# A change to a kernel

A Trainium2 kernel in Tile for eight cores. Each change is traced through the code before it is run; then its result is given, and at the end why.

## The inputs

From the reference program:

~~~python
D_MODEL = 1024
BATCH = 1
SEQ = 2048
DEPTH = 1
HG_HEADS = 8
HG_DK = 128
HG_DV = D_MODEL // HG_HEADS
HG_CHUNK = 64
RET_HEADS = 8
RET_DV = D_MODEL // RET_HEADS
RET_DK = RET_DV // 2
RET_CHUNK = 128
ROPE_BASE = 10000.0
EPS = 1e-6
HG_Q = HG_HEADS * HG_DK
HG_V = HG_HEADS * HG_DV
RET_Q = RET_HEADS * RET_DK
RET_V = RET_HEADS * RET_DV
SPLITS = [HG_Q, HG_Q, HG_V, HG_V, RET_Q, RET_Q, RET_V, RET_V, D_MODEL, D_MODEL]
D_IN = sum(SPLITS)
kernel_name = "hybrid_hgrn2_retention_gated_block"
_drawn_inputs = setup_float32
def setup_float32(seed: int = 0) -> dict:
    key = jax.random.key(0)
    ks = jax.random.split(key, 12)
    f32 = jnp.float32
    x = jax.random.normal(ks[0], (BATCH, SEQ, D_MODEL), f32)
    c = jax.random.normal(ks[1], (BATCH, D_MODEL), f32)
    norm_g = 1.0 + 0.05 * jax.random.normal(ks[2], (DEPTH, D_MODEL), f32)
    w_ada = 0.5 * D_MODEL ** -0.5 * jax.random.normal(ks[3], (DEPTH, D_MODEL, 3 * D_MODEL), f32)
    b_ada = 0.02 * jax.random.normal(ks[4], (DEPTH, 3 * D_MODEL), f32)
    w_in = D_MODEL ** -0.5 * jax.random.normal(ks[5], (DEPTH, D_MODEL, D_IN), f32)
    hg_lb_logits = 0.5 * jax.random.normal(ks[6], (DEPTH + 1, HG_Q), f32)
    hg_norm_g = 1.0 + 0.05 * jax.random.normal(ks[7], (DEPTH, HG_V), f32)
    ret_norm_g = 1.0 + 0.05 * jax.random.normal(ks[8], (DEPTH, RET_V), f32)
    w_out = D_MODEL ** -0.5 * jax.random.normal(ks[9], (DEPTH, D_MODEL, D_MODEL), f32)
    final_g = 1.0 + 0.05 * jax.random.normal(ks[10], (D_MODEL,), f32)
    return {"x": x, "c": c, "norm_g": norm_g, "w_ada": w_ada, "b_ada": b_ada,
            "w_in": w_in, "hg_lb_logits": hg_lb_logits, "hg_norm_g": hg_norm_g,
            "ret_norm_g": ret_norm_g, "w_out": w_out, "final_g": final_g}
def setup_float32(seed=0):
    import zlib
    import numpy as np
    out = dict(_drawn_inputs(seed))
    spreads = {}
    factors = {'norm_g': 4.096, 'b_ada': 3.833, 'hg_lb_logits': 8.0, 'hg_norm_g': 8.0, 'ret_norm_g': 8.0}
    for name, (base, spread) in spreads.items():
        noise = np.random.default_rng([zlib.crc32(name.encode()), seed]).standard_normal(out[name].shape)
        drawn = base * np.exp(spread * noise) if base else spread * noise
        out[name] = __import__('jax').numpy.asarray(drawn.astype(out[name].dtype))
    for name, factor in factors.items():
        out[name] = (out[name] * factor).astype(out[name].dtype)
    return out
def setup_inputs():
    return {k: jnp.asarray(v).astype(jnp.bfloat16) for k, v in setup_float32(0).items()}
~~~

## The kernel

This version passes the check below.

~~~python
import numpy as np
import ml_dtypes
import concourse.bass as bass
from concourse import mybir
BF = mybir.dt.bfloat16
F32 = mybir.dt.float32
U16 = mybir.dt.uint16
A = mybir.AluOpType
AF = mybir.ActivationFunctionType
D, L, P = 1024, 2048, 128
NB, CB = 4, 4
EPS = 1e-6
GROUP = [list(range(8))]
LEVELS = (1, 2, 4, 8, 16, 32, 64)
def input_shard_spec():
    return {"c": (None, ("core_a", "core_b", "hbm")), "w_ada": (None, ("core_a", "core_b", "hbm"), None)}
def _tables():
    pos = np.arange(L, dtype=np.float64)
    inv = 1.0 / (10000.0 ** np.linspace(0.0, 1.0, 32))
    ang = pos[:, None] * inv[None, :]
    cs = np.stack([np.cos(ang), np.sin(ang)])
    cs = cs.reshape(2, 16, P, 32).transpose(2, 0, 1, 3)
    rot = np.zeros((8, P, 2, 16, 2, 32))
    gam = np.zeros((8, P, 1), np.float32)
    i = np.arange(P, dtype=np.float64)
    for h in range(8):
        g = 1.0 - 2.0 ** (-5.0 - h)
        rot[h, :, :, :, 0, :] = cs * (g ** (i + 1))[:, None, None, None]
        rot[h, :, :, :, 1, :] = cs * (g ** -(i + 1) * 64.0 ** -0.5)[:, None, None, None]
        gam[h] = g ** 128
    s = np.arange(P)[:, None]
    masks = np.zeros((P, 7 * 64 + P + P), np.uint16)
    for li, c in enumerate(LEVELS):
        t = np.array([u for u in range(P) if (u // c) % 2 == 1])[None, :]
        masks[:, li * 64:(li + 1) * 64] = (s // (2 * c) == t // (2 * c)) & ((s // c) % 2 == 0)
    masks[:, 448:448 + P] = np.eye(P)
    masks[:, 448 + P:] = s <= np.arange(P)[None, :]
    return (rot.reshape(8, P, 2048).astype(ml_dtypes.bfloat16), gam, masks,
            np.eye(P).astype(ml_dtypes.bfloat16))
def kernel(tc, ins, outs):
    nc = tc.nc
    ET = mybir.EngineType
    with tc.manual_schedule(engines={ET.PE, ET.DVE, ET.Activation, ET.Pool, ET.SP}):
        _kernel(tc, nc, ins, outs[0])
def _kernel(tc, nc, ins, out):
    V, S, G, T = nc.vector, nc.scalar, nc.gpsimd, nc.tensor
    rot_np, gam_np, mask_np, eye_np = _tables()
    rot_d = nc.inline_tensor(rot_np, name="rot_tab")
    gam_d = nc.inline_tensor(gam_np, name="gam_tab")
    mask_d = nc.inline_tensor(mask_np, name="mask_tab")
    eye_d = nc.inline_tensor(eye_np, name="eye_tab")
    with tc.sbuf_pool(name="const", bufs=1) as cp, \
            tc.sbuf_pool(name="work", bufs=2) as wp, \
            tc.psum_pool(name="psum", bufs=2) as pp:
        def ptile(tag, shape=(P, 512), dt=F32, bufs=2):
            return pp.tile(list(shape), dt, tag=tag, name=tag, bufs=bufs)
        def const(name, shape, dt=BF):
            return cp.tile(list(shape), dt, name=name)
        eye = const("eye", [P, P])
        rows = const("rows", [34, P])
        xt = [const(f"xt{j}", [P, D]) for j in range(2)]
        wada = const("wada", [P, 3 * D])
        W = const("W", [P, 8, 1152])
        wout = const("wout", [P, 8, D])
        rot = const("rot", [P, 2, 16, 64])
        gam = const("gam", [P, 1], F32)
        masks = const("masks", [P, 704], U16)
        gnrm = const("gnrm", [P, 2, P])
        fing = const("fing", [P, D])
        mhalf = const("mhalf", [P, 16], F32)
        ones = const("ones", [P, P])
        warm = const("warm", [P, 512])
        mall = const("mall", [P, 8, 16], F32)
        gall = const("gall", [P, 8, 8], F32)
        hTp = [const(f"hTp{j}", [P, 2, 8, 8, 64]) for j in range(2)]
        hT = [hTp[b // 2][:, b % 2] for b in range(NB)]
        mrecv = [const(f"mrecv{j}", [P, 8, P]) for j in range(2)]
        orecv = [const(f"orecv{j}", [P, 8, D]) for j in range(2)]
        csl32 = const("csl32", [P, 3], F32)
        csl = const("csl", [P, 1])
        ccol = const("ccol", [P, 1])
        S.dma_start(out=ccol[:], in_=ins["c"].rearrange("o p -> p o"))
        S.dma_start(out=wada[:, 0:2048], in_=ins["w_ada"][0, :, 0:2048])
        pid = nc.sync.partition_id()
        SP = nc.sync
        def load_x(j, h):
            SP.dma_start(out=xt[j][64 * h:64 * h + 64, :],
                         in_=ins["x"][0, bass.ds(pid * 64 + 512 * (2 * j + h), 64), :])
        wi = ins["w_in"][0].rearrange("(k p) n -> p k n", p=P)
        def loadw(dst, src, n):
            SP.dma_start(out=W[:, :, dst:dst + n], in_=wi[:, :, bass.ds(pid * n + src, n)])
        def hold(ap):
            V.memset(ap, 0.0)
        load_x(0, 0)
        load_x(0, 1)
        SP.dma_start(out=eye[:], in_=eye_d[:, :])
        loadw(128, 1024, 128)
        SP.dma_start(out=rows[0:24, :], in_=ins["b_ada"].rearrange("o (k p) -> (o k) p", p=P))
        SP.dma_start(out=rows[24:32, :], in_=ins["norm_g"].rearrange("o (k p) -> (o k) p", p=P))
        SP.dma_start(out=rows[32:34, :], in_=ins["hg_lb_logits"][:, bass.ds(pid * 128, 128)])
        loadw(0, 0, 128)
        loadw(256, 2048, 128)
        V.memset(warm[:], 0.0)
        V.memset(mhalf[:], -0.5)
        V.memset(ones[:], 1.0)
        S.activation(csl32[:, 2:3], mhalf[:, 0:1], AF.Sigmoid)
        def dummy(n):
            pw = ptile("st", bufs=1)
            for _ in range(n):
                T.matmul(pw[:], ones[:], warm[:], start=True, stop=True)
        dummy(6)
        S.activation(csl32[:, 0:1], ccol[:], AF.Sigmoid)
        V.tensor_tensor(csl[:], ccol[:], csl32[:, 0:1], A.mult)
        mpart = const("mpart", [P, 24], F32)
        amod = const("amod", [P, 24], F32)
        gate = const("gate", [P, D])
        snd = [const(f"snd{b}", [P, 8, 64]) for b in range(NB)]
        xsq = const("xsq", [P, D])
        xn = [const(f"xn{j}", [P, D]) for j in range(2)]
        xr = const("xr", [P, 4], F32)
        pt = ptile("tr", (P, 1024), BF, 1)
        cc_box = tc.collective(replica_groups=GROUP, sems=14, stream="all",
                               shared_outs=[mall[:], gall[:]] + hT + [t[:] for t in mrecv] + [t[:] for t in orecv])
        cc = cc_box.__enter__()
        def bcast(i, dst, src, pat, kw="repeat"):
            inc = cc.remote_dma_broadcast_einops(dst, src, remote_sem=cc.sems[i], **{kw: pat})
            cc.wait_inc(cc.sems[i], inc, acquire=[dst])
        RP, HP, AP_ = "R p f -> S p R f", "R p k f -> S p k R f", "R p S f -> S p R f"
        pm = ptile("proj")
        for n in range(16):
            T.matmul(pm[:, n:n + 1], wada[:, 128 * n:128 * n + 128], csl[:], start=True, stop=True)
        V.tensor_copy(mpart[:, 0:16], pm[:, 0:16])
        dummy(5)
        bcast(0, mall[:], mpart[:, 0:16], RP)
        def xnorm(j):
            S.activation(xsq[:], xt[j][:], AF.Square, accum_out=xr[:, j:j + 1])
            V.tensor_scalar(xr[:, j:j + 1], xr[:, j:j + 1], 1.0 / D, EPS, A.mult, A.add)
            G.tensor_tensor(xr[:, 2 + j:3 + j], xr[:, j:j + 1], mhalf[:, 0:1], A.pow)
            V.tensor_scalar(xn[j][:], xt[j][:], xr[:, 2 + j:3 + j], None, A.mult)
        def xtrans(j):
            px = ptile("lev", (P, 1024), BF)
            for k in range(8):
                T.transpose(px[:, 128 * k:128 * k + 128], xn[j][:, 128 * k:128 * k + 128], eye[:])
            return px[:].rearrange("p (k h i) -> p k h i", k=8, h=2)
        xnorm(0)
        px0 = xtrans(0)
        V.tensor_copy(snd[0][:, 0:4], px0[:, 0:4, 0, :])
        bcast(1, hT[0][:, 0:4], snd[0][:, 0:4], HP)
        S.copy(snd[0][:, 4:8], px0[:, 4:8, 0, :])
        bcast(2, hT[0][:, 4:8], snd[0][:, 4:8], HP)
        S.copy(snd[1][:], px0[:, :, 1, :])
        hold(W[0:1, 0, 384:385])
        loadw(384, 4096, 64)
        loadw(448, 4608, 64)
        loadw(512, 5120, 128)
        SP.dma_start(out=masks[:], in_=mask_d[:, :])
        load_x(1, 0)
        load_x(1, 1)
        T.transpose(pt[:, 0:34], rows[:], eye[0:34, 0:34])
        cols = const("cols", [P, 34], F32)
        V.tensor_copy(cols[:], pt[:, 0:34])
        lb = const("lb", [P, 4], F32)
        V.tensor_tensor(lb[:, 0:1], cols[:, 32:33], cols[:, 33:34], A.subtract)
        S.activation(lb[:, 1:2], lb[:, 0:1], AF.Sigmoid)
        S.activation(lb[:, 2:3], lb[:, 0:1], AF.Sigmoid, scale=-1.0)
        V.tensor_scalar(lb[:, 3:4], lb[:, 2:3], -1.0, None, A.mult)
        V.tensor_reduce(amod[:, 0:16], mall[:].rearrange("p r f -> p f r"), mybir.AxisListType.X, A.add)
        V.tensor_tensor(amod[:, 0:16], amod[:, 0:16], cols[:, 0:16], A.add)
        V.scalar_tensor_tensor(amod[:, 8:16], amod[:, 8:16], 1.0, cols[:, 24:32], A.add, A.mult)
        dummy(8)
        Asb = [const(f"Asb{i}", [P, CB, P]) for i in range(2)]
        qkr = [const(f"qkr{i}", [P, CB, 192]) for i in range(2)]
        for i in range(2):
            V.memset(Asb[i][:], 0.0)
            V.memset(qkr[i][:], 0.0)
        ofin = [const(f"ofin{j}", [P, D]) for j in range(2)]
        st = [dict() for _ in range(NB)]
        def projT(b, col):
            ps = ptile("proj")
            o4 = ps[:].rearrange("p (r i c) -> p c r i", r=2, c=CB)
            for k in range(8):
                T.matmul(o4, W[:, k, col:col + 128],
                         hT[b][:, k].rearrange("p (c r) i -> p c r i", r=2), start=(k == 0), stop=(k == 7))
                if k == 3:
                    yield None
            yield ps
        def projN(b, c, lo, hi):
            ps = ptile("proj")
            for k in range(8):
                T.matmul(ps[:, 0:hi - lo], hT[b][:, k].rearrange("p r i -> p (r i)")[:, 128 * c:128 * c + 128],
                         W[:, k, lo:hi], start=(k == 0), stop=(k == 7))
                if k == 3:
                    yield None
            yield ps
        def gen_qf(b):
            d = st[b]
            for ps in projT(b, 128):
                if ps is None:
                    yield
            sg = wp.tile([P, 512], F32, name="sg", bufs=1)
            S.activation(sg[:], ps[:], AF.Sigmoid)
            d["f"] = f = wp.tile([P, P, CB], F32, name="f")
            G.tensor_scalar(f[:].rearrange("p t c -> p (t c)"), sg[:], lb[:, 2:3], lb[:, 1:2], A.mult, A.add)
            d["kk"] = kk = wp.tile([P, P, CB], BF, name="kk")
            V.tensor_scalar(kk[:].rearrange("p t c -> p (t c)"), sg[:], lb[:, 3:4], lb[:, 2:3], A.mult, A.add)
            d["Tf"] = Tf = [f[:]]
            n = P
            for _ in range(7):
                n //= 2
                tf = wp.tile([P, n, CB], F32, name=f"tf{n}", bufs=(2 if n == 1 else 1))
                pr = Tf[-1].rearrange("p (n two) c -> p n two c", two=2)
                G.tensor_tensor(tf[:], pr[:, :, 0, :], pr[:, :, 1, :], A.mult)
                Tf.append(tf[:])
            yield
            for ps in projT(b, 0):
                if ps is None:
                    yield
            sq = wp.tile([P, 512], BF, name="sq", bufs=1)
            S.activation(sq[:], ps[:], AF.Sigmoid)
            d["q"] = q = wp.tile([P, P, CB], BF, name="q")
            V.tensor_tensor(q[:].rearrange("p t c -> p (t c)"), ps[:], sq[:], A.mult)
            d["Tb"] = Tb = []
            n = P
            for i in range(7):
                tb = wp.tile([P, n, CB], BF, name=f"tb{n}")
                S.copy(tb[:], Tf[i])
                Tb.append(tb[:])
                n //= 2
            yield
        def gen_v(b):
            d = st[b]
            d["vv"] = vv = wp.tile([P, CB, 384], BF, name="vv")
            for c in range(CB):
                for ps in projN(b, c, 256, 640):
                    if ps is None:
                        yield
                S.copy(vv[:, c, :], ps[:, 0:384])
                yield
            qk = vv[:, :, 128:256].rearrange("p c (a h d) -> p c a h d", a=2, h=2)
            m1 = wp.tile([P, CB, 2, 2, 32], BF, name="m1", bufs=1)
            m2 = wp.tile([P, CB, 2, 2, 32], BF, name="m2", bufs=1)
            qkr_ = qkr[b % 2]
            for hh in range(2):
                cs = [rot[:, w, CB * b:CB * b + CB, :].rearrange("p c (a d) -> p c a d", a=2) for w in range(2)]
                G.tensor_tensor(m1[:, :, :, hh, :], qk[:, :, :, hh, :], cs[0], A.mult)
                G.tensor_tensor(m2[:, :, :, hh, :], qk[:, :, :, hh, :], cs[1], A.mult)
            rv_ = qkr_[:, :, 0:128].rearrange("p c (a h d) -> p c a h d", a=2, h=2)
            G.tensor_tensor(rv_[:, :, :, 0, :], m1[:, :, :, 0, :], m2[:, :, :, 1, :], A.subtract)
            G.tensor_tensor(rv_[:, :, :, 1, :], m1[:, :, :, 1, :], m2[:, :, :, 0, :], A.add)
        def gen_g(b):
            d = st[b]
            sz = wp.tile([P, CB, 512], BF, name="sz", bufs=1)
            zz = wp.tile([P, CB, 256], BF, name="zz", bufs=1)
            d["gg"] = gg = wp.tile([P, CB, 256], BF, name="gg")
            for c in range(CB):
                for ps in projN(b, c, 640, 1152):
                    if ps is None:
                        yield
                S.activation(sz[:, c, :], ps[:], AF.Sigmoid)
                V.tensor_tensor(zz[:, c, :], ps[:, 0:256], sz[:, c, 0:256], A.mult)
                if c % 2:
                    cc = slice(c - 1, c + 1)
                    G.tensor_tensor(sz[:, cc, 256:512], sz[:, cc, 256:512],
                                    gnrm[:].rearrange("p a e -> p (a e)").unsqueeze(1).to_broadcast([P, 2, 256]), A.mult)
                    V.tensor_tensor(gg[:, cc], zz[:, cc], sz[:, cc, 256:512], A.mult)
                yield
        def gen_att(b):
            d = st[b]
            q, kk, Tf, Tb, vv = d["q"], d["kk"], d["Tf"], d["Tb"], d["vv"]
            qf = q[:].rearrange("p t c -> p (t c)")
            Ab = Asb[b % 2]
            qkr_ = qkr[b % 2]
            qkT = wp.tile([P, CB, 2, P], BF, name="qkT", bufs=1)
            sc = wp.tile([P, CB, P], BF, name="sc", bufs=1)
            kt = wp.tile([P, CB, P], BF, name="kt", bufs=1)
            def ret_t():
                pq = ptile("tr", (P, 1024), BF, 1)
                for c in range(CB):
                    T.transpose(pq[:, 256 * c:256 * c + 128], qkr_[:, c, 0:128], eye[:])
                    T.transpose(pq[:, 256 * c + 128:256 * c + 256], qkr_[:, c, 64:192], eye[:])
                S.copy(qkT[:].rearrange("p c a t -> p (c a t)"), pq[:])
            def ret_s():
                pscr = ptile("lev")
                for c in range(CB):
                    T.matmul(pscr[:, 128 * c:128 * c + 128], qkT[:, c, 1, :], qkT[:, c, 0, :], start=True, stop=True)
                V.tensor_tensor(sc[:], pscr[:].rearrange("p (c t) -> p c t", c=CB),
                                masks[:, 576:704].unsqueeze(1).to_broadcast([P, CB, P]), A.mult)
            def ret_u():
                pst = ptile("st", bufs=1)
                for c in range(CB):
                    T.matmul(pst[:, 128 * c:128 * c + 128], qkr_[:, c, 64:192], vv[:, c, 256:384], start=True, stop=True)
                d["R"] = Rn = wp.tile([P, CB, P], F32, name="Rn")
                d["Rb"] = Rb = wp.tile([P, CB, P], BF, name="Rb")
                for c in range(CB):
                    prev = Rn[:, c - 1] if c else (st[b - 1]["R"][:, CB - 1] if b else None)
                    if prev is None:
                        V.tensor_copy(Rn[:, 0], pst[:, 0:128])
                    else:
                        V.scalar_tensor_tensor(Rn[:, c], prev, gam[:, 0:1], pst[:, 128 * c:128 * c + 128], A.mult, A.add)
                S.activation(Rb[:], Rn[:], AF.Copy, scale=gam[:, 0:1])
            def outs(a, lhs, vo, lhs2, key):
                po = ptile("o")
                for c in range(CB):
                    first = b == 0 and c == 0
                    T.matmul(po[:, 128 * c:128 * c + 128], lhs(c), vv[:, c, vo:vo + 128], start=True, stop=first)
                    if not first:
                        T.matmul(po[:, 128 * c:128 * c + 128], lhs2(c), d[key][:, c - 1] if c else st[b - 1][key][:, CB - 1],
                                 start=False, stop=True)
                for c in range(CB):
                    S.activation(junk[:], po[:, 128 * c:128 * c + 128], AF.Square, accum_out=ss[:, a, c:c + 1])
                V.tensor_scalar(ss[:, a], ss[:, a], 1.0 / P, EPS, A.mult, A.add)
                G.tensor_tensor(rs[:, a], ss[:, a], mhalf[:, 0:CB], A.pow)
                return po
            def gated(a, po):
                for c in range(CB):
                    V.scalar_tensor_tensor(m_[:, a, c, :], po[:, 128 * c:128 * c + 128], rs[:, a, c:c + 1],
                                           d["gg"][:, c, 128 * a:128 * a + 128], A.mult, A.mult)
            ss = wp.tile([P, 2, CB], F32, name="ss")
            rs = wp.tile([P, 2, CB], F32, name="rs")
            junk = wp.tile([P, P], BF, name="junk")
            m_ = wp.tile([P, 2, CB, P], BF, name="m_", bufs=1)
            pd = ptile("lev")
            for c in range(CB):
                T.matmul(pd[:, 128 * c:128 * c + 128], kk[:, :, c], q[:, :, c], start=True, stop=True)
            V.tensor_tensor(qf, qf, Tb[0].rearrange("p t c -> p (t c)"), A.mult)
            V.copy_predicated(Ab[:], masks[:, 448:576].unsqueeze(1).to_broadcast([P, CB, P]),
                              pd[:].rearrange("p (c t) -> p c t", c=CB))
            yield 1
            for li, c2 in enumerate(LEVELS):
                qv = q[:].rearrange("p (n two w) c -> p n two w c", two=2, w=c2)
                kv = kk[:].rearrange("p (n two w) c -> p n two w c", two=2, w=c2)
                nb = 64 // c2
                pl_ = ptile("lev")
                for c in range(CB):
                    T.matmul(pl_[:, 64 * c:64 * c + 64].rearrange("p (n w) -> p n w", w=c2),
                             kk[:, :, c], qv[:, :, 1, :, c], start=True, stop=True)
                tbv = Tb[li].rearrange("p (n two) c -> p n two c", two=2)
                for dst, src in ((qv[:, :, 1], tbv[:, :, 0, :]), (kv[:, :, 0], tbv[:, :, 1, :])):
                    V.tensor_tensor(dst, dst, src.unsqueeze(2).to_broadcast([P, nb, c2, CB]), A.mult)
                Av = Ab[:].rearrange("p c (n two w) -> p c n two w", two=2, w=c2)
                if c2 == 64 or c2 == 1:
                    ov = Av[:, :, 0, 1, :] if c2 == 64 else Av[:, :, :, 1, 0]
                    V.copy_predicated(ov, masks[:, 64 * li:64 * li + 64].unsqueeze(1).to_broadcast([P, CB, 64]),
                                      pl_[:, 0:256].rearrange("p (c t) -> p c t", c=CB))
                else:
                    V.copy_predicated(
                        Av[:, :, :, 1, :],
                        masks[:, 64 * li:64 * li + 64].rearrange("p (n w) -> p n w", w=c2).unsqueeze(1).to_broadcast([P, CB, nb, c2]),
                        pl_[:, 0:256].rearrange("p (c n w) -> p c n w", c=CB, w=c2))
                yield 1
                if li == 1:
                    ret_t()
                    yield 1
                if li == 2:
                    ret_s()
                    ret_u()
                    yield 1
                if li == 3:
                    poB = outs(1, lambda c: sc[:, c, :], 256, lambda c: qkT[:, c, 0, :], "Rb")
                    yield 1
            pk = ptile("tr", (P, 1024), BF, 1)
            for c in range(CB):
                T.transpose(pk[:, 128 * c:128 * c + 128], kk[:, :, c], eye[:])
            S.copy(kt[:].rearrange("p c d -> p (c d)"), pk[:, 0:512])
            yield 1.5
            pst = ptile("st", bufs=1)
            for c in range(CB):
                T.matmul(pst[:, 128 * c:128 * c + 128], kt[:, c, :], vv[:, c, 0:128], start=True, stop=True)
            d["S"] = Sn = wp.tile([P, CB, P], F32, name="Sn")
            d["Sb"] = Sb = wp.tile([P, CB, P], BF, name="Sb")
            for c in range(CB):
                prev = Sn[:, c - 1] if c else (st[b - 1]["S"][:, CB - 1] if b else None)
                if prev is None:
                    V.tensor_copy(Sn[:, 0], pst[:, 0:128])
                else:
                    V.scalar_tensor_tensor(Sn[:, c], prev, Tf[7][:, 0, c:c + 1], pst[:, 128 * c:128 * c + 128], A.mult, A.add)
            S.copy(Sb[:], Sn[:])
            gated(1, poB)
            yield 1.5
            poA = outs(0, lambda c: Ab[:, c, :], 0, lambda c: q[:, :, c], "Sb")
            yield 2
            gated(0, poA)
            V.tensor_tensor(m_[:, 0], m_[:, 0], m_[:, 1], A.add)
            yield 1.5
            pmt = ptile("tr", (P, 1024), BF, 1)
            mT = wp.tile([P, 512], BF, name="mT")
            for c in range(CB):
                T.transpose(pmt[:, 128 * c:128 * c + 128], m_[:, 0, c, :], eye[:])
            S.copy(mT[:], pmt[:, 0:512])
            mdst = mrecv[b // 2][:, :, 64 * (b % 2):64 * (b % 2) + 64]
            bcast(7 + b, mdst, mT[:].rearrange("p (s f) -> p s f", s=8), AP_, "rearrange")
            yield 0.5
        def gen_fin(blocks, sem, early=True):
            j = blocks[0] // 2
            lo, hi = 64 * (blocks[0] % 2), 64 * (blocks[-1] % 2) + 64
            of = ofin[j]
            orv = orecv[j][lo:hi]
            py = [None, None]
            yb = wp.tile([P, D], F32, name="yb", bufs=1)
            fs = wp.tile([P, 4], F32, name="fs")
            junk = wp.tile([P, 512], BF, name="fj", bufs=1)
            for hh in range(2):
                py[hh] = ptile("proj")
                T.matmul(py[hh][0:hi], eye[:, 0:hi], xt[j][:, 512 * hh:512 * hh + 512], start=True, stop=False)
                for k in range(8):
                    T.matmul(py[hh][0:hi], mrecv[j][:, k, 0:hi], wout[:, k, 512 * hh:512 * hh + 512], start=False, stop=(k == 7))
                    if k == 3:
                        yield
                S.activation(junk[lo:hi], py[hh][lo:hi], AF.Square, accum_out=fs[lo:hi, hh:hh + 1])
                if early:
                    S.copy(yb[lo:hi, 512 * hh:512 * hh + 512], py[hh][lo:hi])
                yield
            V.tensor_tensor(fs[lo:hi, 2:3], fs[lo:hi, 0:1], fs[lo:hi, 1:2], A.add)
            V.tensor_scalar(fs[lo:hi, 2:3], fs[lo:hi, 2:3], 1.0 / D, EPS, A.mult, A.add)
            G.tensor_tensor(fs[lo:hi, 3:4], fs[lo:hi, 2:3], mhalf[lo:hi, 0:1], A.pow)
            for hh in range(2):
                V.scalar_tensor_tensor(of[lo:hi, 512 * hh:512 * hh + 512], yb[lo:hi, 512 * hh:512 * hh + 512] if early else py[hh][lo:hi], fs[lo:hi, 3:4],
                                       fing[lo:hi, 512 * hh:512 * hh + 512], A.mult, A.mult)
            bcast(sem, orv, of[lo:hi], RP)
            for b in blocks:
                SP.dma_start(out=out[0, 512 * b:512 * b + 512, :].rearrange("(r i) d -> i r d", i=64),
                             in_=orecv[j][64 * (b % 2):64 * (b % 2) + 64, :, :])
        def run(*gens):
            for g in gens:
                for _ in g:
                    pass
        def chain(*gens):
            for g in gens:
                yield from g
        def merge(a, b, scale=1.0):
            acc = 0.0
            for w in a:
                acc += w * scale
                while acc >= 1.0:
                    next(b, None)
                    acc -= 1.0
            for _ in b:
                pass
        for k in range(8):
            if k % 3 == 2:
                S.activation(hT[0][:, k], hT[0][:, k], AF.Identity, bias=amod[:, k:k + 1], scale=amod[:, 8 + k:9 + k])
            else:
                V.tensor_scalar(hT[0][:, k], hT[0][:, k], amod[:, 8 + k:9 + k], amod[:, k:k + 1], A.mult, A.add)
        def affine(b):
            for k in range(8):
                V.tensor_scalar(snd[b][:, k, :], snd[b][:, k, :], amod[:, 8 + k:9 + k], amod[:, k:k + 1], A.mult, A.add)
            bcast(b + 2, hT[b], snd[b][:], HP)
        affine(1)
        run(gen_qf(0))
        hold(W[0:1, 0, 640:641])
        loadw(640, 3072, 128)
        loadw(768, 6144, 128)
        loadw(896, 7168, 128)
        loadw(1024, 8192, 128)
        SP.dma_start(out=rot[:].rearrange("p a b c -> p (a b c)"), in_=rot_d[bass.ds(pid, 1), :, :].rearrange("o p f -> (o p) f"))
        SP.dma_start(out=gam[:], in_=gam_d[bass.ds(pid, 1), :, :].rearrange("o p f -> (o p) f"))
        SP.dma_start(out=gnrm[:, 0, :], in_=ins["hg_norm_g"][:, bass.ds(pid * 128, 128)].to_broadcast([P, P]))
        SP.dma_start(out=gnrm[:, 1, :], in_=ins["ret_norm_g"][:, bass.ds(pid * 128, 128)].to_broadcast([P, P]))
        SP.dma_start(out=wada[:, 2048:3072], in_=ins["w_ada"][0, :, 2048:3072])
        run(gen_v(0))
        def gen_x1():
            xnorm(1)
            for _ in range(4):
                yield
            px1 = xtrans(1)
            S.copy(snd[2][:], px1[:, :, 0, :])
            S.copy(snd[3][:], px1[:, :, 1, :])
            yield
            affine(2)
            yield
            affine(3)
        def gen_gate():
            pmg = ptile("proj")
            for n in range(8):
                T.matmul(pmg[:, n:n + 1], wada[:, 2048 + 128 * n:2176 + 128 * n], csl[:], start=True, stop=True)
            V.tensor_copy(mpart[:, 16:24], pmg[:, 0:8])
            bcast(6, gall[:], mpart[:, 16:24], RP)
            SP.dma_start(out=wout[:], in_=ins["w_out"][0].rearrange("(k p) n -> p k n", p=P))
            SP.dma_start(out=fing[:], in_=ins["final_g"].rearrange("(o n) -> o n", o=1).to_broadcast([P, D]))
            for _ in range(6):
                yield
            V.tensor_reduce(amod[:, 16:24], gall[:].rearrange("p r f -> p f r"), mybir.AxisListType.X, A.add)
            V.tensor_tensor(amod[:, 16:24], amod[:, 16:24], cols[:, 16:24], A.add)
            dg = xsq[:].rearrange("p (k e) -> p k e", k=8)
            for k in range(8):
                V.tensor_scalar(dg[:, k], eye[:], amod[:, 16 + k:17 + k], None, A.mult)
            yield
            yield
            for h in range(2):
                pg = ptile("proj")
                for k in range(4):
                    T.matmul(pg[:, 128 * k:128 * k + 128], ones[:], dg[:, 4 * h + k], start=True, stop=True)
                S.copy(gate[:, 512 * h:512 * h + 512], pg[:])
                yield
        def gen_wout():
            for k in range(8):
                V.tensor_tensor(wout[:, k, :], wout[:, k, :], gate[:], A.mult)
                yield
                yield
        def both(a, b):
            for _ in a:
                next(b, None)
                yield
            for _ in b:
                yield
        merge(gen_att(0), both(chain(gen_qf(1), gen_g(0), gen_v(1)), chain(gen_x1(), gen_gate())))
        merge(gen_att(1), both(chain(gen_qf(2), gen_g(1), gen_v(2)), gen_wout()))
        merge(gen_att(2), chain(gen_qf(3), gen_g(2), gen_fin([0, 1], 11), gen_v(3)), 1.25)
        merge(gen_att(3), chain(gen_g(3), gen_fin([2], 12)), 0.65)
        run(gen_fin([3], 13, False))
        cc_box.__exit__(None, None, None)
~~~

## The check

Each version is built for the chip and then run in the instruction-level simulator with its race detector on. The run must end, and the outputs must be finite and agree with the reference within bounds. A version can fail by a data race, a semaphore race, a deadlock, NaN or inf, wrong values, a read of memory that it has not written, or a refusal by the build. The simulator fills memory that was never written with NaN and refuses most reads of bytes that still belong to an earlier tile. Tile gives a tile its slot at its first write; tiles of one tag take their slots in the order in which the code first writes them, while other ready work may be reordered; a deadlock over slots is found when the kernel is built.

## Change 1, to the kernel above

~~~diff
--- before.py
+++ after.py
@@ -132,6 +132,11 @@
         V.tensor_copy(mpart[:, 0:16], pm[:, 0:16])
         dummy(5)
         bcast(0, mall[:], mpart[:, 0:16], RP)
+        Asb = [const(f"Asb{i}", [P, CB, P]) for i in range(2)]
+        qkr = [const(f"qkr{i}", [P, CB, 192]) for i in range(2)]
+        for i in range(2):
+            G.memset(Asb[i][:], 0.0)
+            G.memset(qkr[i][:], 0.0)
         def xnorm(j):
             S.activation(xsq[:], xt[j][:], AF.Square, accum_out=xr[:, j:j + 1])
             V.tensor_scalar(xr[:, j:j + 1], xr[:, j:j + 1], 1.0 / D, EPS, A.mult, A.add)
@@ -168,12 +173,20 @@
         V.tensor_tensor(amod[:, 0:16], amod[:, 0:16], cols[:, 0:16], A.add)
         V.scalar_tensor_tensor(amod[:, 8:16], amod[:, 8:16], 1.0, cols[:, 24:32], A.add, A.mult)
         dummy(8)
-        Asb = [const(f"Asb{i}", [P, CB, P]) for i in range(2)]
-        qkr = [const(f"qkr{i}", [P, CB, 192]) for i in range(2)]
-        for i in range(2):
-            V.memset(Asb[i][:], 0.0)
-            V.memset(qkr[i][:], 0.0)
         ofin = [const(f"ofin{j}", [P, D]) for j in range(2)]
+        pending = []
+        def defer(n, fn):
+            pending.append([n, fn])
+        def tick():
+            for it in pending:
+                it[0] -= 1
+            ready = [it for it in pending if it[0] <= 0]
+            pending[:] = [it for it in pending if it[0] > 0]
+            for _, fn in ready:
+                fn()
+        def flush():
+            while pending:
+                tick()
         st = [dict() for _ in range(NB)]
         def projT(b, col):
             ps = ptile("proj")
@@ -182,7 +195,9 @@
                 T.matmul(o4, W[:, k, col:col + 128],
                          hT[b][:, k].rearrange("p (c r) i -> p c r i", r=2), start=(k == 0), stop=(k == 7))
                 if k == 3:
+                    tick()
                     yield None
+            tick()
             yield ps
         def projN(b, c, lo, hi):
             ps = ptile("proj")
@@ -190,7 +205,9 @@
                 T.matmul(ps[:, 0:hi - lo], hT[b][:, k].rearrange("p r i -> p (r i)")[:, 128 * c:128 * c + 128],
                          W[:, k, lo:hi], start=(k == 0), stop=(k == 7))
                 if k == 3:
+                    tick()
                     yield None
+            tick()
             yield ps
         def gen_qf(b):
             d = st[b]
@@ -200,10 +217,10 @@
             sg = wp.tile([P, 512], F32, name="sg", bufs=1)
             S.activation(sg[:], ps[:], AF.Sigmoid)
             d["f"] = f = wp.tile([P, P, CB], F32, name="f")
+            d["kk"] = kk = wp.tile([P, P, CB], BF, name="kk")
+            d["Tf"] = Tf = [f[:]]
+            d["Tb"] = Tb = []
             G.tensor_scalar(f[:].rearrange("p t c -> p (t c)"), sg[:], lb[:, 2:3], lb[:, 1:2], A.mult, A.add)
-            d["kk"] = kk = wp.tile([P, P, CB], BF, name="kk")
-            V.tensor_scalar(kk[:].rearrange("p t c -> p (t c)"), sg[:], lb[:, 3:4], lb[:, 2:3], A.mult, A.add)
-            d["Tf"] = Tf = [f[:]]
             n = P
             for _ in range(7):
                 n //= 2
@@ -211,6 +228,15 @@
                 pr = Tf[-1].rearrange("p (n two) c -> p n two c", two=2)
                 G.tensor_tensor(tf[:], pr[:, :, 0, :], pr[:, :, 1, :], A.mult)
                 Tf.append(tf[:])
+            defer(1, lambda: V.tensor_scalar(kk[:].rearrange("p t c -> p (t c)"), sg[:], lb[:, 3:4], lb[:, 2:3], A.mult, A.add))
+            def tbcopy(i):
+                def go():
+                    tb = wp.tile([P, P >> i, CB], BF, name=f"tb{P >> i}")
+                    S.copy(tb[:], Tf[i])
+                    Tb.append(tb[:])
+                return go
+            for i in range(7):
+                defer(2 + i, tbcopy(i))
             yield
             for ps in projT(b, 0):
                 if ps is None:
@@ -218,51 +244,53 @@
             sq = wp.tile([P, 512], BF, name="sq", bufs=1)
             S.activation(sq[:], ps[:], AF.Sigmoid)
             d["q"] = q = wp.tile([P, P, CB], BF, name="q")
-            V.tensor_tensor(q[:].rearrange("p t c -> p (t c)"), ps[:], sq[:], A.mult)
-            d["Tb"] = Tb = []
-            n = P
-            for i in range(7):
-                tb = wp.tile([P, n, CB], BF, name=f"tb{n}")
-                S.copy(tb[:], Tf[i])
-                Tb.append(tb[:])
-                n //= 2
+            defer(1, lambda: V.tensor_tensor(q[:].rearrange("p t c -> p (t c)"), ps[:], sq[:], A.mult))
             yield
         def gen_v(b):
             d = st[b]
             d["vv"] = vv = wp.tile([P, CB, 384], BF, name="vv")
+            m1 = wp.tile([P, CB, 2, 2, 32], BF, name="m1", bufs=1)
+            m2 = wp.tile([P, CB, 2, 2, 32], BF, name="m2", bufs=1)
+            qkr_ = qkr[b % 2]
+            qk = vv[:, :, 128:256].rearrange("p c (a h d) -> p c a h d", a=2, h=2)
+            rv_ = qkr_[:, :, 0:128].rearrange("p c (a h d) -> p c a h d", a=2, h=2)
+            def rotary(c0):
+                cc = slice(c0, c0 + 2)
+                for hh in range(2):
+                    cs = [rot[:, w, CB * b + c0:CB * b + c0 + 2, :].rearrange("p c (a d) -> p c a d", a=2) for w in range(2)]
+                    G.tensor_tensor(m1[:, cc, :, hh, :], qk[:, cc, :, hh, :], cs[0], A.mult)
+                    G.tensor_tensor(m2[:, cc, :, hh, :], qk[:, cc, :, hh, :], cs[1], A.mult)
+                G.tensor_tensor(rv_[:, cc, :, 0, :], m1[:, cc, :, 0, :], m2[:, cc, :, 1, :], A.subtract)
+                G.tensor_tensor(rv_[:, cc, :, 1, :], m1[:, cc, :, 1, :], m2[:, cc, :, 0, :], A.add)
             for c in range(CB):
                 for ps in projN(b, c, 256, 640):
                     if ps is None:
                         yield
                 S.copy(vv[:, c, :], ps[:, 0:384])
-                yield
-            qk = vv[:, :, 128:256].rearrange("p c (a h d) -> p c a h d", a=2, h=2)
-            m1 = wp.tile([P, CB, 2, 2, 32], BF, name="m1", bufs=1)
-            m2 = wp.tile([P, CB, 2, 2, 32], BF, name="m2", bufs=1)
-            qkr_ = qkr[b % 2]
-            for hh in range(2):
-                cs = [rot[:, w, CB * b:CB * b + CB, :].rearrange("p c (a d) -> p c a d", a=2) for w in range(2)]
-                G.tensor_tensor(m1[:, :, :, hh, :], qk[:, :, :, hh, :], cs[0], A.mult)
-                G.tensor_tensor(m2[:, :, :, hh, :], qk[:, :, :, hh, :], cs[1], A.mult)
-            rv_ = qkr_[:, :, 0:128].rearrange("p c (a h d) -> p c a h d", a=2, h=2)
-            G.tensor_tensor(rv_[:, :, :, 0, :], m1[:, :, :, 0, :], m2[:, :, :, 1, :], A.subtract)
-            G.tensor_tensor(rv_[:, :, :, 1, :], m1[:, :, :, 1, :], m2[:, :, :, 0, :], A.add)
+                if c % 2:
+                    rotary(c - 1)
+                yield
         def gen_g(b):
             d = st[b]
             sz = wp.tile([P, CB, 512], BF, name="sz", bufs=1)
             zz = wp.tile([P, CB, 256], BF, name="zz", bufs=1)
             d["gg"] = gg = wp.tile([P, CB, 256], BF, name="gg")
+            def mult_z(c, ps):
+                return lambda: V.tensor_tensor(zz[:, c, :], ps[:, 0:256], sz[:, c, 0:256], A.mult)
+            def mult_g(c):
+                cc = slice(c - 1, c + 1)
+                return lambda: V.tensor_tensor(gg[:, cc], zz[:, cc], sz[:, cc, 256:512], A.mult)
             for c in range(CB):
                 for ps in projN(b, c, 640, 1152):
                     if ps is None:
                         yield
                 S.activation(sz[:, c, :], ps[:], AF.Sigmoid)
-                V.tensor_tensor(zz[:, c, :], ps[:, 0:256], sz[:, c, 0:256], A.mult)
+                defer(1, mult_z(c, ps))
                 if c % 2:
                     cc = slice(c - 1, c + 1)
                     G.tensor_tensor(sz[:, cc, 256:512], sz[:, cc, 256:512],
                                     gnrm[:].rearrange("p a e -> p (a e)").unsqueeze(1).to_broadcast([P, 2, 256]), A.mult)
-                    V.tensor_tensor(gg[:, cc], zz[:, cc], sz[:, cc, 256:512], A.mult)
+                    defer(3, mult_g(c))
                 yield
         def gen_att(b):
             d = st[b]
@@ -308,7 +336,7 @@
                                  start=False, stop=True)
                 for c in range(CB):
                     S.activation(junk[:], po[:, 128 * c:128 * c + 128], AF.Square, accum_out=ss[:, a, c:c + 1])
-                V.tensor_scalar(ss[:, a], ss[:, a], 1.0 / P, EPS, A.mult, A.add)
+                G.tensor_scalar(ss[:, a], ss[:, a], 1.0 / P, EPS, A.mult, A.add)
                 G.tensor_tensor(rs[:, a], ss[:, a], mhalf[:, 0:CB], A.pow)
                 return po
             def gated(a, po):
@@ -348,21 +376,21 @@
                         masks[:, 64 * li:64 * li + 64].rearrange("p (n w) -> p n w", w=c2).unsqueeze(1).to_broadcast([P, CB, nb, c2]),
                         pl_[:, 0:256].rearrange("p (c n w) -> p c n w", c=CB, w=c2))
                 yield 1
-                if li == 1:
+                if li == 2:
                     ret_t()
                     yield 1
-                if li == 2:
+                if li == 3:
                     ret_s()
                     ret_u()
                     yield 1
-                if li == 3:
+                if li == 6:
                     poB = outs(1, lambda c: sc[:, c, :], 256, lambda c: qkT[:, c, 0, :], "Rb")
                     yield 1
             pk = ptile("tr", (P, 1024), BF, 1)
             for c in range(CB):
                 T.transpose(pk[:, 128 * c:128 * c + 128], kk[:, :, c], eye[:])
             S.copy(kt[:].rearrange("p c d -> p (c d)"), pk[:, 0:512])
-            yield 1.5
+            yield 2
             pst = ptile("st", bufs=1)
             for c in range(CB):
                 T.matmul(pst[:, 128 * c:128 * c + 128], kt[:, c, :], vv[:, c, 0:128], start=True, stop=True)
@@ -376,7 +404,7 @@
                     V.scalar_tensor_tensor(Sn[:, c], prev, Tf[7][:, 0, c:c + 1], pst[:, 128 * c:128 * c + 128], A.mult, A.add)
             S.copy(Sb[:], Sn[:])
             gated(1, poB)
-            yield 1.5
+            yield 2
             poA = outs(0, lambda c: Ab[:, c, :], 0, lambda c: q[:, :, c], "Sb")
             yield 2
             gated(0, poA)
@@ -405,7 +433,9 @@
                 for k in range(8):
                     T.matmul(py[hh][0:hi], mrecv[j][:, k, 0:hi], wout[:, k, 512 * hh:512 * hh + 512], start=False, stop=(k == 7))
                     if k == 3:
+                        tick()
                         yield
+                tick()
                 S.activation(junk[lo:hi], py[hh][lo:hi], AF.Square, accum_out=fs[lo:hi, hh:hh + 1])
                 if early:
                     S.copy(yb[lo:hi, 512 * hh:512 * hh + 512], py[hh][lo:hi])
@@ -424,6 +454,7 @@
             for g in gens:
                 for _ in g:
                     pass
+            flush()
         def chain(*gens):
             for g in gens:
                 yield from g
@@ -431,11 +462,15 @@
             acc = 0.0
             for w in a:
                 acc += w * scale
+                if acc < 1.0:
+                    tick()
                 while acc >= 1.0:
-                    next(b, None)
+                    if next(b, tick) is tick:
+                        tick()
                     acc -= 1.0
             for _ in b:
                 pass
+            flush()
         for k in range(8):
             if k % 3 == 2:
                 S.activation(hT[0][:, k], hT[0][:, k], AF.Identity, bias=amod[:, k:k + 1], scale=amod[:, 8 + k:9 + k])
@@ -446,18 +481,17 @@
                 V.tensor_scalar(snd[b][:, k, :], snd[b][:, k, :], amod[:, 8 + k:9 + k], amod[:, k:k + 1], A.mult, A.add)
             bcast(b + 2, hT[b], snd[b][:], HP)
         affine(1)
-        run(gen_qf(0))
         hold(W[0:1, 0, 640:641])
+        SP.dma_start(out=rot[:].rearrange("p a b c -> p (a b c)"), in_=rot_d[bass.ds(pid, 1), :, :].rearrange("o p f -> (o p) f"))
+        SP.dma_start(out=gam[:], in_=gam_d[bass.ds(pid, 1), :, :].rearrange("o p f -> (o p) f"))
         loadw(640, 3072, 128)
         loadw(768, 6144, 128)
         loadw(896, 7168, 128)
         loadw(1024, 8192, 128)
-        SP.dma_start(out=rot[:].rearrange("p a b c -> p (a b c)"), in_=rot_d[bass.ds(pid, 1), :, :].rearrange("o p f -> (o p) f"))
-        SP.dma_start(out=gam[:], in_=gam_d[bass.ds(pid, 1), :, :].rearrange("o p f -> (o p) f"))
         SP.dma_start(out=gnrm[:, 0, :], in_=ins["hg_norm_g"][:, bass.ds(pid * 128, 128)].to_broadcast([P, P]))
         SP.dma_start(out=gnrm[:, 1, :], in_=ins["ret_norm_g"][:, bass.ds(pid * 128, 128)].to_broadcast([P, P]))
         SP.dma_start(out=wada[:, 2048:3072], in_=ins["w_ada"][0, :, 2048:3072])
-        run(gen_v(0))
+        run(chain(gen_qf(0), gen_v(0)))
         def gen_x1():
             xnorm(1)
             for _ in range(4):
@@ -506,6 +540,6 @@
         merge(gen_att(0), both(chain(gen_qf(1), gen_g(0), gen_v(1)), chain(gen_x1(), gen_gate())))
         merge(gen_att(1), both(chain(gen_qf(2), gen_g(1), gen_v(2)), gen_wout()))
         merge(gen_att(2), chain(gen_qf(3), gen_g(2), gen_fin([0, 1], 11), gen_v(3)), 1.25)
-        merge(gen_att(3), chain(gen_g(3), gen_fin([2], 12)), 0.65)
+        merge(gen_att(3), chain(gen_g(3), gen_fin([2], 12)), 0.8)
         run(gen_fin([3], 13, False))
         cc_box.__exit__(None, None, None)
~~~

### Trace

1. The diff in order.
 - Asb/qkr memsets move earlier and go from V to G.
 - `pending`, `defer`, `tick`, `flush` are added. `projT`/`projN` tick at k == 3 and again at their end.
 - `gen_qf`: the kk multiply is deferred by 1, the Tb copies by 2 to 8, the q multiply by 1.
 - `gen_v`: rotary runs in two halves, tags m1, m2.
 - `gen_g`: `mult_z` is deferred by 1, `mult_g` by 3 (tags zz, sz, gg).
 - `outs`: the ss `tensor_scalar` goes from V to G.
 - `gen_att`: ret_t moves to li 2, ret_s/ret_u to li 3, outs(1) to li 6. Two yields of 1.5 become 2.
 - `gen_fin` ticks. `run` and `merge` flush. `merge` ticks when it has no work to advance.
 - rot and gam load earlier. gen_qf(0) and gen_v(0) are chained. The last scale goes from 0.65 to 0.8.

2. Memsets on G. Asb and qkr are bf16 SBUF constants; the Trainium skill's page "GPSIMD Engine Reference" lists memset among its operations, and only PSUM is closed to it. The first readers or partial writers are rotary and `copy_predicated`, both emitted later, and Tile orders them across engines. Each name is still created once. Closed.

3. G `tensor_scalar` on ss. ss is an SBUF F32 tile written by the S `accum_out`; the operand forms match the G `tensor_scalar` already used on sg. The following G pow reads the same partitions. Closed.

4. Are kk, q and Tb of block 0 emitted before gen_att(0) reads them? gen_qf(0) has 4 yields.
 - The kk multiply, Tb copies 0 to 6 and the q multiply stand in `pending`. gen_v(0) supplies 8 ticks, and `run` ends with `flush()`, whose `while pending: tick()` empties the list.
 - gen_att(0) starts after that and takes `Tb` as the same list object, now of length 7, appended in order because the counts are 2 to 8.
 For blocks 1 to 3 the producer sits in the preceding merge, which also flushes. Closed by the flush.

5. Rotary halves. `rotary(c - 1)` at c = 1 and c = 3 covers chunks 0:2 and 2:4, after `S.copy(vv[:, c, :], ...)` for both chunks of the half. rot and gam are loaded before `run(chain(...))`. The rot slice `CB * b + c0` ends at 16 for b = 3, c0 = 2: in bounds. Closed.

6. The proj tag with bufs 2. A deferred `mult_z(c, ps)` reads ps after the next projection's k 0 to 3 are written. With gen_gate taking a proj tile between two projections, could PE wait on a V read that is emitted later? That V read depends on the finished ps and the S sigmoid, not on the waiting matmul, so no cycle appears here.

7. gen_g against `gated`. gen_g(b) runs inside the merge whose first argument is gen_att(b), so no flush separates them: the flush comes after the loop. Is gg complete when `gated(1, poB)` reads it?
 - Yield weights of gen_att before `gated(1, poB)`: 1 after pd; 7 for the levels; 1 each after ret_t, after ret_s/ret_u and after poB, 3 in all. Subtotal 11. Then `yield 2` after kt. Sum 13.
 - For b = 0 the scale is 1.0. Every weight is at least 1, so `if acc < 1.0: tick()` never fires, and exactly 13 advances of `both(...)` are made.

8. Those 13 advances run by hand. `both` advances chain(gen_qf(1), gen_g(0), gen_v(1)) once per step; its other side, gen_x1 and gen_gate, contains no `tick()`.
 - Steps 1 to 4: gen_qf(1), one mid yield and one end yield per projection. One tick each.
 - Steps 5, 6: gen_g c = 0. Steps 7, 8: c = 1. Step 8 ticks, then defers `mult_g(1)` with 3.
 - Steps 9, 10: c = 2. Step 11: c = 3, first half; the third tick after step 8 fires `mult_g(1)`, writing gg[:, 0:2].
 - Step 12: c = 3, second half. `tick()` stands before `yield ps`, so it precedes the new entries; then come the sigmoid, `defer(1, mult_z(3, ps))`, the G multiply, and `defer(3, mult_g(3))`.
 - Step 13: gen_v(1), c = 0, k = 3. One tick: `mult_z(3)` fires, and the `mult_g(3)` count goes from 3 to 2.
 gen_att(0) is then resumed. `mult_g(3)` would fire at step 15.

9. What `gated(1, poB)` does at that point. It loops c = 0 to 3 and reads `d["gg"][:, c, 128:256]`. For c = 0 and 1 the bytes came from `mult_g(1)`. For c = 2 and 3 no instruction emitted so far has written gg[:, 2:4]; the only writer is `mult_g(3)`, still in `pending`. Tile derives dependencies from the order in which instructions are written, so this read gets no wait on that later write; the write instead becomes one that follows the read. No schedule puts it right.
 The old code issued the gg multiply directly, and its 12.5 weight gave 12 steps, exactly the end of gen_g. The new 13th step covers one of the three ticks needed.

10. Contents of those bytes. gg has two slots under its tag, and block 0 is its first tile, so the second half of that slot was never written: the simulator's NaN fill.
 For block 1, gen_g(1) again ends at step 12 of a 13-step count, and the slot is again fresh. For block 2 the slot still carries an earlier tile's second half. At scale 1.25, 13 becomes 16.25, so 16 advances: gen_g(2) ends at 12 and gen_fin's ticks at 13, 14 and 15 fire `mult_g(3)` in time, so that block escapes.

11. Remaining places. The block 3 merge has scale 0.8, with gen_g(3) first in its chain (8 steps); 13 × 0.8 = 10.4 gives 10 advances, and idle rounds tick as well, so `mult_g` lands in time. The moved ret_t, ret_s and ret_u keep their order among themselves, and poB is still made before `gated(1, poB)`. No earlier failure shows up in these places.

12. Weighing. One fault is found, certain on every schedule: in block 0, `gated(1, poB)` reads gg[:, 2:4] before the deferred `mult_g(3)` is issued. It would show as a read of never-written bytes, which hold the NaN fill, so the nearest rival label is E; the cause named is the unwritten read. The forecast is a failure of that kind.

Verdict before the run: it reads memory that it has not written, or goes out of bounds (chance of passing: 4 in 100).

### Result

The version read memory that it had not written, or went out of bounds.

~~~text
concourse.bass_interp.WorkerFailure: Worker process crashed during simulation: 6 (exit code 1)
Worker 6 raised RuntimeError: Attempt to read data for sbuf tensor gg_491 (id: 95) accessed memory that's uninitialized
~~~

## Trying a fix

Steps 7 to 10 already found this. The tensor in the message, `gg`, is the tile whose half `gg[:, 2:4]` waits on `mult_g(3)`, still pending when `gated(1, poB)` reads it. Worker 6 is merely the core reported. Blocks 0 and 1 both need that write by the one tick of advance 13.

~~~diff
--- before.py
+++ after.py
@@ -291,5 +291,5 @@
                     G.tensor_tensor(sz[:, cc, 256:512], sz[:, cc, 256:512],
                                     gnrm[:].rearrange("p a e -> p (a e)").unsqueeze(1).to_broadcast([P, 2, 256]), A.mult)
-                    defer(3, mult_g(c))
+                    defer(3 if c == 1 else 1, mult_g(c))
                 yield
         def gen_att(b):
~~~

The tick of advance 13 now fires `mult_z(3)` and then `mult_g(3)`, since `ready` keeps the list order, so both halves of `gg` are written before `gated(1, poB)` in blocks 0 and 1. Blocks 2 and 3 have ticks to spare. No tile or slot is added. VectorE may wait for the Pool multiply on `sz`, which needs only earlier work, so no cycle arises. The remaining risk is a fault behind the crash, in the later blocks. Chance of passing: 88 in 100.

The patched version passed the check.

The run confirms that the read of `gg` is now preceded by its write, and that no second fault stood behind the crash; it was not run on a chip. The patch cures the fault by order and leaves `mult_g(1)` deferred by 3. It gives up two ticks of the deferral of `mult_g(3)` in every block, so VectorE takes that multiply sooner after the Pool multiply on `sz`. In blocks 0 and 1 no tick is left to spare.

## Why change 1 failed

Tile takes dependencies from the order in which instructions are written, so a read emitted before its only writer gets no wait on it, and a flush after the loop comes too late. In the first kernel gen_g wrote gg directly on V, without a queue, and in blocks 0 and 1 gen_g had just ended when `gated(1, poB)` was reached.

On a chip the program would multiply by leftover SBUF bytes, so results would be harmed (not run).

The trace in hindsight. Steps 7 to 9 decided it, and the recount agrees. Step 3 is false in "the operand forms match the G `tensor_scalar` already used on sg": the sg call passes the columns `lb[:, 2:3]` and `lb[:, 1:2]`, while the new call passes the immediates 1.0 / P and EPS. Step 10's "the slot is again fresh" for block 1 is a guess about slot choice, though the early read in block 1 follows from the same count, and the shorter deferral cures it there too. Step 11's block 3 holds, but in the failing version with no spare tick: one idle tick and two from gen_fin. The patched version needs one of those three. It leaves the doubts of steps 2, 3 and 6 untouched and passes, which settles them for the check.

To carry over. When writes are moved into a queue drained by ticks inside interleaved generators, count the ticks between each deferred write's queuing and its first reader in the other generator, per merge and scale, since a flush at the merge's end does not cover a reader inside it.
